# A change to a kernel

A Trainium2 kernel in raw Bass. Each change is traced through the code before it is run; then its result is given, and at the end why.

## The inputs

From the reference program:

~~~python
D_MODEL = 1024
BATCH = 1
SEQ = 256
DEPTH = 1
DEC_BATCH = 8
DEC_SEQ = 1
PAST_LEN = 2048
PAGE_SIZE = 128
N_MEM = 256
CHUNK = 128
A_GROUPS = 4
A_GROUP_DIM = 128
A_WIDTH = A_GROUPS * A_GROUP_DIM
B_PAIRS = ((128, 1), (512, 4), (2048, 16))
B_HEADS_PER_GROUP = 4
B_HEADS = B_HEADS_PER_GROUP * len(B_PAIRS)
B_HEAD_DIM = 64
B_WIDTH = B_HEADS * B_HEAD_DIM
B_OUT = B_HEADS_PER_GROUP * B_HEAD_DIM
BAND_BLOCK = 128
C_HEADS = 4
C_HEAD_DIM = 128
C_WIDTH = C_HEADS * C_HEAD_DIM
N_BRANCH = 3
REL_BUCKETS = 32
REL_MAX_DIST = 2048
N_EXPERTS = 32
TOP_K = 4
D_FF = D_MODEL
SWIGLU_LIMIT = 7.0
SWIGLU_ALPHA = 1.702
MOE_BLOCK = 128
EPS = 1e-6
NEG_INF = -1e30
IN_SPLITS = (B_WIDTH, 2 * B_WIDTH, 3 * B_WIDTH, 3 * B_WIDTH + A_WIDTH, 3 * B_WIDTH + 2 * A_WIDTH, 3 * B_WIDTH + 2 * A_WIDTH + C_WIDTH)
IN_WIDTH = 3 * B_WIDTH + 2 * A_WIDTH + C_WIDTH + N_BRANCH * D_MODEL
kernel_name = 'hybrid_gmlp_dilated_moe_step'
~~~

The reference program's inputs, by name, type and shape:

~~~text
x_prompt: float32 [1, 256, 1024]
x_sample: float32 [8, 1, 1024]
cache_win0_kv: float32 [1, 8, 128, 2, 4, 64]
cache_win1_kv: float32 [1, 8, 512, 2, 4, 64]
cache_win2_kv: float32 [1, 8, 2048, 2, 4, 64]
cache_mem_kv: float32 [1, 8, 256, 2, 4, 128]
mem_prompt: float32 [1, 256, 1024]
rel_bias: float32 [32, 12]
norm_mix: float32 [1, 1024]
norm_mem: float32 [1, 1024]
w_in: float32 [1, 1024, 6912]
ln_v_g: float32 [1, 512]
ln_v_b: float32 [1, 512]
w_spatial: float32 [1, 4, 128, 128]
b_spatial: float32 [1, 4, 128]
w_mem_kv: float32 [1, 1024, 1024]
w_branch_a: float32 [1, 512, 1024]
w_branch_b: float32 [1, 256, 1024]
w_branch_c: float32 [1, 512, 1024]
w_out: float32 [1, 1024, 1024]
norm_ffn: float32 [1, 1024]
w_router: float32 [1, 1024, 32]
b_router: float32 [1, 32]
w_gate_up: float32 [1, 32, 1024, 2048]
b_gate_up: float32 [1, 32, 2048]
w_down: float32 [1, 32, 1024, 1024]
b_down: float32 [1, 32, 1024]
norm_final: float32 [1024]
~~~

## The kernel

This version passes the check below. Parts that the changes do not touch are left out, as marked.

~~~python
import math
from contextlib import ExitStack
import concourse.bass as bass
import numpy as np
from concourse import mybir
F32 = mybir.dt.float32
BF16 = mybir.dt.bfloat16
I32 = mybir.dt.int32
U32 = mybir.dt.uint32
ALU = mybir.AluOpType
ACT = mybir.ActivationFunctionType
AX = mybir.AxisListType
P = 128
D = 1024
KD = D // P
SEQ = 256
NS = 8
NT = SEQ + NS
TILES = ((0, 128), (128, 128), (256, NS))
PAIRS = ((128, 1), (512, 4), (2048, 16))
NG = len(PAIRS)
HPG = 4
NH = NG * HPG
HD = 64
BW = NH * HD
REL_BUCKETS = 32
REL_MAX_DIST = 2048
AG = 4
NM = 256
CH = 4
CD = 128
E = 32
TOPK = 4
EPS = 1e-6
NEG = -1e30
LIMIT = 7.0
ALPHA = 1.702
C_SCALE = 1.0 / math.sqrt(CD)
B_SCALE = 1.0 / math.sqrt(HD)
SLOTS = 64
PASSES = -(-NT // SLOTS)
CHUNKS = KD + KD // 2
ROUND = 2
HALF = NS // 2
VALUE_ROUNDS = {7: 0, 11: 1, 15: 2, 17: 3}
USED = CHUNKS - 2
PAIRED = KD // 2
PARTS = 3
HANK = 384
QO, KO, VO, UO, ZO, CO, GO = 0, BW, 2 * BW, 3 * BW, 3 * BW + 512, 3 * BW + 1024, 3 * BW + 1536
def t5_bucket(dist):
    dist = np.maximum(np.asarray(dist), 0)
    exact = REL_BUCKETS // 2
    ratio = np.log(np.maximum(dist, exact) / exact) / math.log(REL_MAX_DIST / exact)
    large = np.minimum(exact + (ratio * (REL_BUCKETS - exact)).astype(np.int32), REL_BUCKETS - 1)
    return np.where(dist < exact, dist, large).astype(np.int32)
# ... lines 57 to 79 left out
    def cols(w, a, b):
        return w[0, :, a:b].rearrange("(k p) c -> p k c", p=P)
    def whole(w, p):
        return w[0].rearrange("(k p) c -> p k c", p=p)
# ... lines 84 to 92 left out
def schedule():
    s = [("vec",)] + [("memT", k) for k in range(KD)] + [("xn",)] + [("kc", h) for h in range(CH)] + [("xT", k) for k in range(KD)]
    s += [("vc", t) for t in range(2)] + [("kct", t) for t in range(2)]
    s += [("q", m) for m in range(6)] + [("rel", g) for g in range(NG)] + [("sbias",), ("wsp",)] + [("k", m) for m in range(6)]
    s += [("v", t, 0) for t in range(3)] + [("v", t, 1) for t in range(3)]
    s += [("kt", t, n) for t in range(3) for n in range(2)] + [("qc", m) for m in range(4)]
    big = [("zv", t) for t in range(3)] + [("zu", m) for m in range(4)]
    s += [("qs", 0), ("qs", 1), ("qcs",), big[0], ("qrest",), ("vts",), ("qlow",), ("selfb",)]
    big = big[1:]
    for b in range(NS):
        if b == 3:
            s += [("norm_v",)]
        s += [("sk", b), ("skc", b)]
        if b < len(big):
            s += [big[b]]
    s += [("vat",), ("sp", 0), ("sp", 1), ("sp", 2), ("sp", 3), ("slog",)]
    units = [("C", h, t) for t in range(2) for h in range(CH)] + [("B", h, t) for t in range(2) for h in range(HPG)]
    for n in range(len(units) + 2):
        if n < len(units):
            s += [("score", n, units[n])]
        if n < 16:
            s += [("p" if n % 2 == 0 else "g", "a", n // 2)]
        if 1 <= n <= len(units):
            s += [("turn", n - 1, units[n - 1])]
        if n >= 2:
            s += [("mix", n - 2, units[n - 2])]
        if n == 2:
            s += [("stop",)]
# ... lines 121 to 131 left out
            s += [("p", br, m), ("g", br, m)]
    s += [("wos", 0), ("wos", 1), ("wo", 0, 0), ("woz", 0), ("wo", 0, 1), ("woz", 1), ("scale", 0), ("hi", 2), ("hi", 0)]
    s += [("wo", 1, 0), ("xt", 2, 0), ("xt", 0, 0), ("rest", 2), ("wo", 1, 1), ("xt", 0, 1), ("xt", 1, 0), ("scale", 1), ("xt", 1, 1)]
    s += [("rest", 0), ("hi", 1), ("lo", 2), ("rt",), ("rest", 1), ("lg",), ("top",), ("lo", 0), ("lo", 1), ("pos",)]
    return s
ROTATING = {"vec", "wsp", "rel", "sbias", "memT", "kc", "xT", "vc", "kct", "q", "k", "v", "kt", "qc", "qs", "qcs", "vts",
            "selfb", "skc", "zv", "zu", "vat", "sp", "p", "g", "ssum", "svb", "svc", "svbt", "svct", "wos", "wo", "woz", "xt", "rt", "lg", "pos"}
LAST_USE = {("kc", 3): 0, ("vc", 1): 1, ("q", 3): 2, ("k", 1): 3, ("k", 5): 4, ("v", 2, 0): 5, ("v", 2, 1): 6, ("qc", 3): 7,
            ("zv", 2): 8, ("zu", 3): 9}
for _n, _br in enumerate("acb"):
    LAST_USE[("g", _br, 3)] = 10 + 3 * _n
    LAST_USE[("p", _br, 7)] = 11 + 3 * _n
    LAST_USE[("g", _br, 7)] = 12 + 3 * _n
LAST_USE[("wo", 1, 0)] = 19
LAST_USE[("wo", 1, 1)] = 20
NORMED = {2: 0, 0: 1, 1: 2}
ROWS_DONE = {("wo", 0, 0): 1, ("woz", 0): 2, ("wo", 0, 1): 3, ("woz", 1): 4, ("wo", 1, 0): 5, ("wo", 1, 1): 6}
def build(nc, I, C, O):
# ... lines 150 to 155 left out
    with ExitStack() as ctx:
        def sb(name, shape, dt=F32):
            return ctx.enter_context(nc.sbuf_tensor(name, shape, dt))
        def sem(name):
            return ctx.enter_context(nc.semaphore(name))
        weights_at = sb("weights", [P, CHUNKS * 2048])
        scratch = weights_at[:, 0:4 * 2048]
        ring = weights_at[:, 4 * 2048:CHUNKS * 2048]
        def block_view(name, p=P):
            n = block_at[name] % 4
            k = blocks[block_at[name]][1].shape[1]
            c = blocks[block_at[name]][1].shape[2]
            return ring[0:p, n * 4096:n * 4096 + k * c].rearrange("p (k c) -> p k c", k=k)
        def chunk_slot(k):
            return k if k < 4 else 4 + (k - 2) % 8
        def chunk_view(k):
            n = chunk_slot(k)
            return weights_at[:, n * 2048:(n + 1) * 2048]
        kv_b = [scratch[:, n * 1792:n * 1792 + 768].rearrange("p (g c) -> p g c", g=NG) for n in range(2)]
        kv_c = [scratch[:, n * 1792 + 768:(n + 1) * 1792].rearrange("p (t c) -> p t c", t=2) for n in range(2)]
        mixed_s = scratch[0:3 * 32 + HPG, 6656:7424]
        probs = [scratch[:, 3584 + n * 768:3584 + (n + 1) * 768] for n in range(2)]
        probs_t = [scratch[:, 5120 + n * 768:5120 + (n + 1) * 768] for n in range(2)]
        mem_tok = scratch[:, 3584:3584 + 2048].rearrange("p (t c) -> p t c", t=2)
        prod = scratch[:, 6656:6656 + 1024]
        q_parts = scratch[0:PARTS * E, 3584:4224].bitcast(BF16)
        q_mid = scratch[0:NS, 4224:4864].bitcast(BF16)
        q_rest = scratch[0:NS, 4864:6144]
        hT = sb("hT", [P, KD, NT])
        acc = hT
        merged = sb("merged", [P, KD, NT])
        memT = merged[:, :, 0:NM]
        x1 = sb("x1", [P, 3, D])
        hank = x1[:, :, :].rearrange("p t c -> p (t c)").rearrange("p (h k) -> p h k", h=NH)
# ... lines 190 to 207 left out
        ident, triu, before, flip, valid = (sq[:, 0:P], sq[:, P:2 * P], sq[:, 2 * P:3 * P], sq[:, 3 * P:4 * P],
                                            sq[:, 4 * P:4 * P + 3])
        ones = sb("ones", [P, P])
        pick_b = sb("pick_b", [PARTS * E, NS], BF16)
# ... lines 212 to 221 left out
        sels = pair[0:REL_BUCKETS, 0:(NG + 1) * P].rearrange("p (g x) -> p g x", g=NG + 1)
        hrow = scratch[0:HPG, 6656:6656 + NG * HANK].rearrange("p (g x) -> p g x", g=NG)
        stat = sb("stat", [P, 40])
        bn = sb("bn", [P, 3, 6])
        bna = sb("bna", [P, 3, 2])
        flat = merged[:, :, :].rearrange("p k t -> p (k t)")
        qs, slf = flat[0:NS, 0:BW + 512], flat[0:NS, BW + 512:2 * BW + 512]
        sbias = sb("sbias", [P, 2 * NH])
        slog = sb("slog", [NS, NH])
        sdiag = sb("sdiag", [NS, NS, NH])
        samp = sb("samp", [P, NS * NH + NS * 2 * CH])
        sB, sC = samp[:, 0:NS * NH], samp[:, NS * NH:]
        smax = sb("smax", [P, NS * NH + NS * 2 * CH])
# ... lines 235 to 264 left out
        lg = small[:, 0:96].rearrange("p (t e) -> p t e", t=3)
# ... lines 266 to 282 left out
        psum = ctx.enter_context(nc.psum_tensor("psum", [P, 8 * 512], F32))
        bank = [psum[:, n * 512:(n + 1) * 512] for n in range(4)]
        wide = [psum[:, (4 + 2 * n) * 512:(6 + 2 * n) * 512] for n in range(2)]
        p_h, p_hT, p_y, p_x = psum[:, 0:1024], psum[:, 1024:2048].rearrange("p (k s) -> p k s", k=KD), wide[0][:, 0:512], wide[0][:, 512:1024]
        p_a = [[psum[:, n * 512:n * 512 + NT] for n in pair_of] for pair_of in ((2, 3), (6, 7))]
        p_gT = wide[1][:, 0:NT]
        square_out = (wide[1], bT_all, wide[0])
        rel_rows = nc.dram_tensor("rel_rows", [NG, HPG, HANK], F32)
        s_sq, s_vecr, s_wsp, s_rel, s_sels, s_lnw, s_bsp, s_w00 = (sem("in_" + n) for n in (
            "square", "vectors", "wsp", "rel", "sample", "lnw", "bsp", "w00"))
        s_router_in, s_gfin_in, s_brow_in, s_grow_in = sem("in_router"), sem("in_gfin"), sem("in_brow"), sem("in_g_ffn_row")
        s_mem_in = [sem(f"in_mem{t}") for t in range(2)]
        s_x_in, s_xagain = sem("in_x"), sem("in_x_again")
        s_block_in = [sem(f"block_in{n}") for n in range(4)]
# ... lines 297 to 299 left out
        s_taken = [sem(f"taken{n}") for n in range(3)]
        s_done = {n: sem("ready_" + n) for n in (
            "ones", "vec", "wspT", "rel_aug", "hrow", "sbias", "xn", "memn", "memT", "xT", "kcT", "kvc", "q", "k", "v", "ktok", "qc",
            "qs", "vts", "sdiag", "selfb", "sk", "va", "vraw", "uT", "aT", "sexp", "sprob", "parmax", "bs", "cs", "th", "merged",
            "masks", "posm", "bexp", "lgs")}
        s_hstore, s_hank, s_kv_in, s_kv_used, s_out = sem("hankel_stored"), sem("in_hankel"), sem("kv_in"), sem("kv_used"), sem("out")
        s_kvin = [sem(f"kv_in{n}") for n in range(2)]
        s_qzero, s_qhi, s_qrest, s_qmid, s_qlow, s_qspread, s_qread = (
            sem("sample_q_" + n) for n in ("zeroed", "high", "rest", "mid", "low", "spread", "read"))
        s_valin = [sem(f"values_in{n}") for n in range(ROUND)]
        s_smix = sem("sample_mix")
        s_kvout, s_kvcout, s_vaout = sem("out_kv"), sem("out_memkv"), sem("out_chunk_v")
        s_copy = sem("out_shift")
        s_score, s_max, s_exp, s_prob, s_turned, s_pt, s_mixed, s_mixout = (sem("att_" + n) for n in (
            "scores", "max", "exp", "probs", "turned", "probs_t", "mixed", "out"))
# ... lines 315 to 317 left out
        s_dve, s_act = sem("dve_step"), sem("act_step")
# ... lines 319 to 326 left out
        s_finj, s_fin, s_finT = sem("final_turned"), sem("final_rows"), sem("final_added")
        def taken(eng, *s):
            eng.wait_ge(s_taken[job[s] % 3], job[s] // 3 + 1)
        block = ctx.enter_context(nc.Block())
        @block.sync
        def _(sp):
# ... lines 333 to 343 left out
            def shift(g, bs):
                w = PAIRS[g][0]
                if w > 512:
                    src = caches[g][0, bs.start, 1:w].rearrange("w a h c -> (w a h c)").rearrange("(e r x) -> e r x", e=16, r=8)
                    dst = O[6 + g][0, bs.start, 0:w - 1].rearrange("w a h c -> (w a h c)").rearrange("(e r x) -> e r x", e=16, r=8)
                else:
                    src = caches[g][0, bs, 1:w].rearrange("b w a h c -> b (w a h c)").rearrange("b (e x) -> e b x", e=16)
                    dst = O[6 + g][0, bs, 0:w - 1].rearrange("b w a h c -> b (w a h c)").rearrange("b (e x) -> e b x", e=16)
                sp.dma_start(dst, src).then_inc(s_copy, 16)
            for n, (name, src) in enumerate(blocks):
                if n >= 4:
                    sp.wait_ge(s_job, last_job[n - 4])
                sp.dma_start(block_view(name, src.shape[0]), src).then_inc(s_block_in[n % 4], 16)
                if 4 <= n and copies:
                    shift(*copies.pop(0))
                if name == "gc1":
                    sp.wait_ge(s_mixed, 2 * (CH + HPG))
                    sp.dma_start(x1[:, 0:2, :], I["x_prompt"][0].rearrange("(t p) c -> p t c", p=P)).then_inc(s_xagain, 16)
                    sp.dma_start(x1[0:NS, 2, :], I["x_sample"][:, 0, :]).then_inc(s_xagain, 16)
                    sp.wait_ge(s_kvcout, 16)
# ... lines 364 to 367 left out
            def chunk(e, k):
                s = chunk_slot(k)
                if k < KD:
                    src = I["w_gate_up"][0, e, k * P:(k + 1) * P, :]
                    dst = chunk_view(k)
                else:
                    r = (k - KD) * 2 * P
                    src = I["w_down"][0, e, r:r + 2 * P, :].rearrange("(p j) c -> p j c", p=P)
                    dst = chunk_view(k).rearrange("p (j c) -> p j c", j=2)
                sp.dma_start(dst, src).then_inc(s_chunk_in[s], 16)
            def chunk_dyn(e, k):
                s = chunk_slot(k)
                if k < KD:
                    src = I["w_gate_up"][0, bass.ds(e, 1), k * P:(k + 1) * P, :].rearrange("e p c -> p (e c)")
                    dst = chunk_view(k)
                else:
                    r = (k - KD) * 2 * P
                    src = I["w_down"][0, bass.ds(e, 1), r:r + 2 * P, :].rearrange("e (p j) c -> p (e j) c", p=P)
                    dst = chunk_view(k).rearrange("p (j c) -> p j c", j=2)
                sp.dma_start(dst, src).then_inc(s_chunk_in[s], 16)
# ... lines 388 to 394 left out
            def one_expert(n33, n32, e):
                for k in range(CHUNKS):
                    if k == CHUNKS - 1:
                        sp.wait_ge(s_y, n33 + 1)
                    elif k == KD - 1:
                        sp.wait_ge(s_gu, n32 * 2)
                    elif k < KD:
                        sp.wait_ge(s_used, n32 * USED + (k + 1 - USED))
                    else:
                        sp.wait_ge(s_used, n32 * USED + (k - USED))
                    chunk_dyn(e, k)
# ... lines 406 to 422 left out
        def _(pool):
# ... lines 424 to 438 left out
            taken(pool, "rel", NG - 1)
            pool.dma_start(rel_rows[:].rearrange("g h x -> h g x"), hrow).then_inc(s_hstore, 16)
            pool.wait_ge(s_hstore, 16)
            src = bass.AP(rel_rows, 0, [[1, P], [HANK, NH], [1, 2 * P]])
            taken(pool, "xT", KD - 1)
            pool.dma_start(hank, src).then_inc(s_hank, 16)
            nc.gpsimd.memset(q_parts, 0.0).then_inc(s_qzero, 1)
            def stream(a, b, rows_b, rows_c, landed):
                for g, (w, dil) in enumerate(PAIRS):
                    src = caches[g][0, b, :, a].rearrange("(j r) h c -> j r (h c)", r=dil)[:, 0, :]
                    pool.dma_start(rows_b[:, g, :], src).then_inc(landed, 16)
                src = I["cache_mem_kv"][0, b, :, a].rearrange("(t p) h c -> p t (h c)", p=P)
                pool.dma_start(rows_c, src).then_inc(landed, 16)
            def keys(b):
                if b >= 2:
                    pool.wait_ge(s_kv_used, b - 1)
                stream(0, b, kv_b[b % 2], kv_c[b % 2], s_kvin[b % 2])
            def values(b):
                if b < ROUND:
                    pool.wait_ge(s_kv_used, NS - 1 + b)
                else:
                    pool.wait_ge(s_job, job[("svc", b // ROUND - 1)] + 1)
                stream(1, b, kv_b[b % ROUND], kv_c[b % ROUND], s_valin[b % ROUND])
            keys(0)
            keys(1)
            taken(pool, "kct", 1)
            dst = O[5][0, 0].rearrange("(t p) a h c -> p t (a h c)", p=P)
            pool.dma_start(dst, kvc).then_inc(s_kvcout, 16)
            taken(pool, "v", 2, 1)
            taken(pool, "kt", 2, 1)
            for a, rows in ((0, k_tok), (1, v_tok)):
                for g, (w, _) in enumerate(PAIRS):
                    c = slice(g * 256, (g + 1) * 256)
                    first = 0 if w >= SEQ else 1
                    dst = O[2 + g][0, 0, :, a].rearrange("(t p) h c -> p t (h c)", p=P)
                    pool.dma_start(dst, rows[:, first:2, c]).then_inc(s_kvout, 16)
                    pool.dma_start(O[6 + g][0, :, w - 1, a].rearrange("b h c -> b (h c)"), rows[0:NS, 2, c]).then_inc(s_kvout, 16)
            for b in range(2, NS):
                keys(b)
            for b in range(ROUND):
                values(b)
            pool.wait_ge(s_done["va"], 1)
            pool.dma_start(O[9][0, :, 0].rearrange("b g c -> b (g c)"), va[0:NS, 2, :]).then_inc(s_vaout, 16)
            pool.wait_ge(s_done["lgs"], 1)
            nc.gpsimd.partition_all_reduce(smax[:], samp[:], P, bass.bass_isa.ReduceOp.max).then_inc(s_done["parmax"], 1)
            for b in range(ROUND, NS):
                values(b)
            pool.wait_ge(s_job, job[("rt",)] + 1)
            nc.gpsimd.memset(y_tok, 0.0).then_inc(s_yzero, 1)
            nc.gpsimd.memset(acc[:], 0.0).then_inc(s_acczero, 1)
# ... lines 489 to 495 left out
        def _(pe):
            def mm(out, lhsT, rhs, start=True, stop=True, **kw):
                return nc.tensor.matmul(out, lhsT, rhs, start=start, stop=stop, **kw)
            def turn(out, in_, n):
                return nc.tensor.transpose(out, in_, ident[0:n, 0:n])
            landed = set()
            def weights(name):
                n = block_at[name]
                if name not in landed:
                    pe.wait_ge(s_block_in[n % 4], 16 * (n // 4 + 1))
                    landed.add(name)
                return block_view(name, blocks[n][1].shape[0])
            def wide_tile(out, w, m, rhs, kn=KD):
                for k in range(kn):
                    last = mm(out, w[:, k, m * P:(m + 1) * P], rhs[:, k, :], k == 0, k == kn - 1)
                return last
            def row_tile(out, lhs, w, t, n):
                t0, tn = TILES[t]
                for k in range(KD):
                    last = mm(out[0:tn, 0:n], lhs[:, k, t0:t0 + tn], w[:, k, 0:n], k == 0, k == KD - 1)
                return last
            pe.wait_ge(s_sq, 16)
            pe.wait_ge(s_done["ones"], 2)
            for s in steps:
# ... lines 520 to 590 left out
                    taken(pe, "v", 2, 1)
                    for i in range(NH // 2):
                        last = turn(o[:, i * NS:(i + 1) * NS], v_tok[0:NS, 2, i * P:(i + 1) * P], NS)
                elif kind == "selfb":
                    pe.wait_ge(s_done["sdiag"], 1)
                    last = mm(o[:, 0:NS * NH], ones[0:NS, :], sdiag[:].rearrange("p b h -> p (b h)"))
                elif kind == "sk":
                    b, = a
                    if b == 0:
                        pe.wait_ge(s_qmid, 2)
                        pe.wait_ge(s_qlow, 1)
                    if b >= 2:
                        pe.wait_ge(s_qread, b - 1)
                    spread = pick_b[:, b:b + 1].to_broadcast([PARTS * E, P])
                    mm(wide[b % 2][:, 0:512], spread, q_parts[:, 0:512])
                    mm(wide[b % 2][:, 512:BW], spread, q_parts[:, 512:BW]).then_inc(s_qspread, 1)
                elif kind == "skc":
                    last = mm(o, pick_b[:, a[0]:a[0] + 1].to_broadcast([PARTS * E, P]), q_parts[:, BW:BW + 512])
                elif kind == "zv":
                    last = row_tile(o, hT, weights("zv"), a[0], 512)
                elif kind == "zu":
                    last = wide_tile(o[:, 0:NT], weights("zu"), a[0], hT)
                elif kind == "vat":
                    pe.wait_ge(s_done["va"], 1)
# ... lines 615 to 635 left out
                elif kind == "score":
# ... lines 637 to 639 left out
                    if what == "C":
                        mm(wide[0][:, 0:NM], qcT[:, h, t * P:(t + 1) * P], kcT[:, h, :]).then_inc(s_score, 1)
                    else:
                        pe.wait_ge(s_hank, 16)
# ... lines 644 to 701 left out
                elif kind in ("svbt", "svct"):
                    r, = a
                    pe.wait_ge(s_smix, 2 * r + (1 if kind == "svbt" else 2))
                    c0, cn = (0, 2) if kind == "svbt" else (HPG * HD, CH)
                    rows = 32 * (HALF - 1) + HPG
# ... lines 707 to 751 left out
            def gather(count):
                pe.wait_ge(s_p, count)
                for k in range(KD):
                    ks, out = slice(k * P, (k + 1) * P), p_x[:, k * SLOTS:(k + 1) * SLOTS]
                    for t in range(2):
                        for n in range(PARTS):
                            mm(out, xparts[:, n, t, ks], sel_p[:, t, :], t + n == 0, False)
                    last = mm(out, xparts[0:PARTS * E, 0, 2, ks], sel_p[0:PARTS * E, 2, :], False, True)
                last.then_inc(s_gath, 1)
            def scatter(n33, j):
                if j >= 2:
                    pe.wait_ge(s_acc, n33 * KD + 2 * (j - 1))
                cs = slice(j * P, (j + 1) * P)
                mm(p_a[j % 2][0], y_upper[:, cs], gT[0:SLOTS, :])
                mm(p_a[j % 2][1], y_lower[:, cs], gT[SLOTS:2 * SLOTS, :]).then_inc(s_scat, 1)
            def turn_gates():
                for t, (t0, tn) in enumerate(TILES):
                    last = turn(p_gT[:, t0:t0 + tn], sel_g[0:tn, t, :], tn)
                last.then_inc(s_gturn, 1)
            def column_pair(out, stationary, left, right, first, final):
                mm(out[0:SLOTS], stationary, left, first, final, skip_group_check=True)
                return mm(out[SLOTS:2 * SLOTS], stationary, right, first, final, skip_group_check=True)
# ... lines 774 to 849 left out
        def _(dve):
            done = [0]
            def seq(ins):
                done[0] += 1
                ins.then_inc(s_dve, 1)
                dve.wait_ge(s_dve, done[0])
            def rms_scale(r, n, count):
                dve.wait_ge(s_ss, count)
                nc.vector.tensor_scalar(r, r, 1.0 / n, EPS, ALU.mult, ALU.add).then_inc(s_ms, 1)
            V = nc.vector
# ... lines 860 to 870 left out
            for s in steps:
                kind, a = s[0], s[1:]
                if kind in ROTATING:
                    n = job[s]
                    o = bank[n % 3]
                    free = s_taken[n % 3]
                    def ready(n=n):
                        dve.wait_ge(s_job, n + 1)
                    def own(n=n):
                        dve.wait_ge(s_taken[n % 3], n // 3 + 1)
                if kind == "vec":
# ... lines 882 to 884 left out
                elif kind == "wsp":
                    ready()
                    V.tensor_tensor(wspT[:], o.rearrange("p (g i) -> p g i", g=AG),
                                        triu.unsqueeze(1).to_broadcast([P, AG, P]), ALU.mult).then_inc(free, 1)
                    V.tensor_copy(pick_b[:], quarters[0:PARTS * E, 0:NS])
                elif kind == "sbias":
# ... lines 891 to 921 left out
                elif kind in ("qs", "qcs"):
                    c, w = (a[0] * 384, 384) if kind == "qs" else (BW, 512)
                    ready()
                    V.tensor_copy(qs[:, c:c + w], o[0:NS, 0:w]).then_inc(free, 1)
                    own()
                    if kind == "qcs":
                        seq(V.tensor_tensor(slf, qs[:, 0:BW], k_tok[0:NS, 2, :], ALU.mult))
                        seq(V.tensor_reduce(slog[:], slf.rearrange("p (h c) -> p h c", c=HD), AX.X, ALU.add))
                        seq(V.tensor_tensor(slog[:], slog[:], sbias[0:NS, NH:2 * NH], ALU.add))
                        V.tensor_tensor(sdiag[:], ident[0:NS, 0:NS].unsqueeze(2).to_broadcast([NS, NS, NH]),
                                        slog[:].unsqueeze(1).to_broadcast([NS, NS, NH]), ALU.mult).then_inc(s_done["sdiag"], 1)
                elif kind == "qrest":
                    dve.wait_ge(s_qhi, 1)
                    V.tensor_tensor(q_rest, qs, q_parts[0:NS, :], ALU.subtract).then_inc(s_qrest, 1)
                elif kind == "qlow":
                    dve.wait_ge(s_qmid, 1)
                    V.tensor_tensor(q_parts[2 * E:2 * E + NS, :], q_rest, q_mid, ALU.subtract).then_inc(s_qlow, 1)
                elif kind == "vts":
                    ready()
                    V.tensor_copy(vts[:], o[:, 0:NH // 2 * NS].rearrange("p (i b) -> p i b", i=NH // 2)).then_inc(free, 1)
                    own()
                elif kind == "selfb":
                    ready()
                    V.tensor_copy(sself[:], o[:, 0:NS * NH]).then_inc(free, 1)
                    own()
                elif kind == "sk":
                    b, = a
                    dve.wait_ge(s_kvin[b % 2], 64 * (b // 2 + 1))
                    dve.wait_ge(s_qspread, b + 1)
                    V.tensor_tensor(prod[:, 0:BW], kv_b[b % 2].rearrange("p g c -> p (g c)"), wide[b % 2][:, 0:BW], ALU.mult).then_inc(s_qread, 1)
                    dve.wait_ge(s_qread, b + 1)
                    seq(V.tensor_reduce(sB[:, b * NH:(b + 1) * NH], prod[:, 0:BW].rearrange("p (h c) -> p h c", c=HD), AX.X, ALU.add))
                elif kind == "skc":
                    b, = a
                    ready()
                    V.tensor_tensor(prod.rearrange("p (t c) -> p t c", t=2), kv_c[b % 2], o.unsqueeze(1).to_broadcast([P, 2, 512]),
                                        ALU.mult).then_inc(free, 1)
                    own()
                    dve.sem_inc(s_kv_used, 1)
                    seq(V.tensor_reduce(sC[:, b * 8:(b + 1) * 8], prod.rearrange("p (h c) -> p h c", c=CD), AX.X, ALU.add))
                elif kind == "norm_v":
                    taken(dve, "zv", 2)
                    for t, (_, tn) in enumerate(TILES):
                        seq(V.bn_stats(bn[0:tn, t, :], va[0:tn, t, :]))
# ... lines 966 to 977 left out
                elif kind == "vat":
# ... lines 979 to 983 left out
                    V.tensor_tensor(t3, o[:, 0:AG * NS].rearrange("p (g b) -> p g b", g=AG),
                                        w00[:].unsqueeze(2).to_broadcast([P, AG, NS]), ALU.mult).then_inc(free, 1)
                    own()
                    seq(V.tensor_tensor(t3, t3, bsp[:, :, 0:1].to_broadcast([P, AG, NS]), ALU.add))
                    V.tensor_tensor(uT[:, :, SEQ:NT], uT[:, :, SEQ:NT], t3, ALU.mult).then_inc(s_done["aT"], 1)
                elif kind == "sp":
# ... lines 990 to 992 left out
                    V.tensor_tensor(t2, o[:, 0:SEQ].rearrange("p (t i) -> p t i", t=2),
                                        bsp[:, g, :].unsqueeze(1).to_broadcast([P, 2, P]), ALU.add).then_inc(free, 1)
                    own()
                    seq(V.tensor_tensor(uT[:, g, 0:SEQ], uT[:, g, 0:SEQ], tmp[1][:, 0:SEQ], ALU.mult))
# ... lines 997 to 1178 left out
            def count_over():
                n = job[("pos",)]
                seq(V.tensor_reduce(most, bank[n % 3][0:1, 3 * E:4 * E], AX.X, ALU.max))
                V.tensor_copy(over[:], most).then_inc(s_taken[n % 3], 1)
                dve.wait_ge(s_taken[n % 3], n // 3 + 1)
                dve.sem_inc(s_done["posm"], 1)
            def gate_weights():
                dve.wait_ge(s_texp, 1)
                seq(V.tensor_tensor(gw, ex, msk, ALU.mult))
                seq(V.tensor_reduce(gsum, gw, AX.X, ALU.add))
                seq(V.reciprocal(gsum, gsum))
                seq(V.tensor_tensor(gw, gw, gsum.unsqueeze(2).to_broadcast([P, 3, E]), ALU.mult))
                seq(V.tensor_scalar(gws[:], gw, 1.0 / ALPHA, None, ALU.mult))
                seq(V.memset(sel_b, 0.0))
                gate_slots = sel_g.rearrange("p t (a z e) -> p t a z e", a=2, z=2)
                seq(V.memset(sel_g, 0.0))
                V.tensor_copy(gate_slots[:, :, :, 0, :], gw.unsqueeze(2).to_broadcast([P, 3, 2, E])).then_inc(s_pg, 1)
            def select_p(b, e):
                first = iota[:, b * SLOTS:(b + 1) * SLOTS] if isinstance(b, int) else iota[:, bass.ds(b * SLOTS, SLOTS)]
                place = posm[:, :, e:e + 1] if isinstance(e, int) else posm[:, :, bass.ds(e, 1)]
                V.tensor_tensor(sel_p, first.unsqueeze(1).to_broadcast([P, 3, SLOTS]), place.to_broadcast([P, 3, SLOTS]),
                                ALU.is_equal).then_inc(s_p, 1)
            def add_up(n33, j):
                dve.wait_ge(s_scat, n33 * PAIRED + (j + 1))
                for c, part in ((j, 0), (PAIRED + j, 1)):
                    V.tensor_tensor(acc[:, c, :], p_a[j % 2][part], acc[:, c, :], ALU.add).then_inc(s_acc, 1)
# ... lines 1205 to 1245 left out
            for t, (_, tn) in enumerate(TILES):
                dve.wait_ge(s_finj, t + 1)
                V.tensor_tensor(x1[0:tn, t, :], x1[0:tn, t, :], wide[t % 2][0:tn, :], ALU.add).then_inc(s_finT, 1)
            rms_scale(stat[:, 28:31], D, 14)
            dve.wait_ge(s_rt, 6)
# ... lines 1251 to 1256 left out
        def _(act):
            A = nc.scalar
            done = [0]
            def seq(ins):
                done[0] += 1
                ins.then_inc(s_act, 1)
                act.wait_ge(s_act, done[0])
# ... lines 1264 to 1267 left out
            def squares(dst, src, junk):
                A.activation(junk, src, ACT.Square, accum_out=dst).then_inc(s_ss, 1)
# ... lines 1270 to 1281 left out
            for s in steps:
                kind, a = s[0], s[1:]
                if kind in ROTATING:
# ... lines 1285 to 1287 left out
                    def take(out, in_, name, n=n, free=free):
                        act.wait_ge(s_job, n + 1)
                        A.copy(out, in_).then_inc(free, 1)
                if kind == "xn":
                    act.wait_ge(s_ms, 2)
# ... lines 1293 to 1312 left out
                elif kind == "qcs":
                    for x in (("qs", 0), ("qs", 1), ("qcs",)):
                        taken(act, *x)
                    act.wait_ge(s_qzero, 1)
                    A.copy(q_parts[0:NS, :], qs).then_inc(s_qhi, 1)
                elif kind == "qrest":
                    act.wait_ge(s_qrest, 1)
                    A.copy(q_mid, q_rest).then_inc(s_qmid, 1)
                    A.copy(q_parts[E:E + NS, :], q_rest).then_inc(s_qmid, 1)
                elif kind in ("svb", "svc"):
                    c, w = (0, HPG * HD) if kind == "svb" else (HPG * HD, CH * CD)
                    act.wait_ge(s_job, n + 1)
                    if kind == "svb" and a[0] == 2:
                        taken(act, "svct", 0)
                    at = slice(64 * (a[0] % 2), 64 * (a[0] % 2) + 32 * (ROUND - 1) + HPG)
                    A.copy(mixed_s[at, c:c + w], o[at, 0:w]).then_inc(free, 1)
                    if a[0] % 2 == 1:
                        act.wait_ge(free, n // 3 + 1)
# ... lines 1331 to 1355 left out
                elif kind == "turn":
# ... lines 1357 to 1359 left out
                    if n2 >= 2:
                        act.wait_ge(s_mixed, n2 - 1)
                    A.copy(probs_t[n2 % 2][:, 0:w], wide[1][:, 0:w]).then_inc(s_pt, 1)
                elif kind == "g":
                    br_, m = a
# ... lines 1365 to 1369 left out
                elif kind == "wos":
                    act.wait_ge(s_job, n + 1)
                    act.wait_ge(s_bias, 1)
                    A.copy(sample_part[:, a[0], :], o).then_inc(free, 1)
                elif kind in ("wo", "woz"):
                    t, n2 = a if kind == "wo" else (2, a[0])
# ... lines 1376 to 1379 left out
                elif kind == "xt":
                    t, n2 = a
                    t0, tn = TILES[t]
                    if n2 == 1:
                        act.wait_ge(s_job, n + 1)
                        A.copy(rowsT[:, 4:8, t0:t0 + tn], o.rearrange("p (k t) -> p k t", t=tn)).then_inc(free, 1)
                elif kind == "scale":
                    g, = a
# ... lines 1388 to 1396 left out
                elif kind == "rest":
# ... lines 1398 to 1400 left out
                    if t == 2:
                        A.copy(xparts[E:E + NS, 0, 2, :], xr[0:NS, 2, :])
                    A.copy(xparts[0:tn, 1, t, :], xr[0:tn, t, :]).then_inc(s_xmid, 1)
                elif kind == "rt":
                    act.wait_ge(s_job, n + 1)
                    A.copy(lgT[:], o[:, 0:NT]).then_inc(free, 1)
                elif kind == "bias":
                    act.wait_ge(s_brow_in, 16)
                    act.wait_ge(s_vaout, 16)
                    mid = flat_qk.bitcast(BF16)[0:E, 0:2 * D]
                    A.copy(bias[0:E, 0:2 * D], brow).then_inc(s_bhi, 1)
                    act.wait_ge(s_bres, 1)
                    A.copy(mid, brow).then_inc(s_bmid, 1)
                    A.copy(bias[E:2 * E, 0:2 * D], brow).then_inc(s_bmid, 1)
                elif kind == "top":
                    act.wait_ge(s_tmax, 1)
                    A.activation(ex, ex, ACT.Exp).then_inc(s_texp, 1)
                    act.dma_start(gfin, I["norm_final"].rearrange("(a d) -> a d", a=1).to_broadcast([P, D])).then_inc(s_gfin_in, 16)
            def take_x(n33):
                act.wait_ge(s_gath, n33 + 1)
                A.copy(xg, p_x.rearrange("p (k s) -> p k s", k=KD)).then_inc(s_xf, 1)
            def take_gates(n32):
                act.wait_ge(s_gturn, n32 + 1)
                A.copy(gT, p_gT).then_inc(s_gT, 1)
# ... lines 1425 to 1451 left out
_INS = ["x_prompt", "x_sample", "cache_win0_kv", "cache_win1_kv", "cache_win2_kv", "cache_mem_kv", "mem_prompt", "rel_bias", "norm_mix",
        "norm_mem", "w_in", "ln_v_g", "ln_v_b", "w_spatial", "b_spatial", "w_mem_kv", "w_branch_a", "w_branch_b", "w_branch_c", "w_out",
        "norm_ffn", "w_router", "b_router", "w_gate_up", "b_gate_up", "w_down", "b_down", "norm_final"]
_OUTS = [(1, SEQ, D), (NS, 1, D), (1, 1, 128, 2, HPG, HD), (1, 1, 256, 2, HPG, HD), (1, 1, 256, 2, HPG, HD), (1, 1, NM, 2, CH, CD),
         (1, NS, 128, 2, HPG, HD), (1, NS, 512, 2, HPG, HD), (1, NS, 2048, 2, HPG, HD), (1, NS, 1, AG, 128)]
def kernel(**inputs):
# ... lines 1458 to 1461 left out
    for name in _INS:
        a = np.ascontiguousarray(inputs[name])
        arrays[f"in_{name}"] = a
        ins[name] = nc.dram_tensor(f"in_{name}", a.shape, mybir.dt.from_np(a.dtype), kind="ExternalInput").ap()
    for name, a in shape_constants().items():
        arrays[f"const_{name}"] = a
        consts[name] = nc.dram_tensor(f"const_{name}", a.shape, F32, kind="ExternalInput").ap()
    outs = [nc.dram_tensor(f"out_{i}", shape, F32, kind="ExternalOutput").ap() for i, shape in enumerate(_OUTS)]
# ... lines 1470 to 1473 left out
~~~

## The check

Each version is built for the chip and then run in the instruction-level simulator with its race detector on. The run must end, and the outputs must be finite and agree with the reference within bounds. A version can fail by a data race, a semaphore race, a deadlock, NaN or inf, wrong values, a read of memory that it has not written, or a refusal by the build. The simulator fills memory that was never written with NaN and refuses most reads of bytes that still belong to an earlier tile.

## Change 1, to the kernel above

~~~diff
--- before.py
+++ after.py
@@ -41,6 +41,7 @@
 PASSES = -(-NT // SLOTS)
 CHUNKS = KD + KD // 2
 ROUND = 2
+KEYS = 3
 HALF = NS // 2
 VALUE_ROUNDS = {7: 0, 11: 1, 15: 2, 17: 3}
 USED = CHUNKS - 2
@@ -99,12 +100,12 @@
     big = [("zv", t) for t in range(3)] + [("zu", m) for m in range(4)]
     s += [("qs", 0), ("qs", 1), ("qcs",), big[0], ("qrest",), ("vts",), ("qlow",), ("selfb",)]
     big = big[1:]
-    for b in range(NS):
-        if b == 3:
+    s += [("sk", 0), ("sk", 1)]
+    for b in range(2, NS):
+        s += [big[b - 2], ("sk", b), ("sdot", b - 2)]
+        if b == 5:
             s += [("norm_v",)]
-        s += [("sk", b), ("skc", b)]
-        if b < len(big):
-            s += [big[b]]
+    s += [("sdot", NS - 2), ("sdot", NS - 1)]
     s += [("vat",), ("sp", 0), ("sp", 1), ("sp", 2), ("sp", 3), ("slog",)]
     units = [("C", h, t) for t in range(2) for h in range(CH)] + [("B", h, t) for t in range(2) for h in range(HPG)]
     for n in range(len(units) + 2):
@@ -135,7 +136,7 @@
     s += [("rest", 0), ("hi", 1), ("lo", 2), ("rt",), ("rest", 1), ("lg",), ("top",), ("lo", 0), ("lo", 1), ("pos",)]
     return s
 ROTATING = {"vec", "wsp", "rel", "sbias", "memT", "kc", "xT", "vc", "kct", "q", "k", "v", "kt", "qc", "qs", "qcs", "vts",
-            "selfb", "skc", "zv", "zu", "vat", "sp", "p", "g", "ssum", "svb", "svc", "svbt", "svct", "wos", "wo", "woz", "xt", "rt", "lg", "pos"}
+            "selfb", "zv", "zu", "vat", "sp", "p", "g", "ssum", "svb", "svc", "svbt", "svct", "wos", "wo", "woz", "xt", "rt", "lg", "pos"}
 LAST_USE = {("kc", 3): 0, ("vc", 1): 1, ("q", 3): 2, ("k", 1): 3, ("k", 5): 4, ("v", 2, 0): 5, ("v", 2, 1): 6, ("qc", 3): 7,
             ("zv", 2): 8, ("zu", 3): 9}
 for _n, _br in enumerate("acb"):
@@ -180,7 +181,7 @@
         prod = scratch[:, 6656:6656 + 1024]
         q_parts = scratch[0:PARTS * E, 3584:4224].bitcast(BF16)
         q_mid = scratch[0:NS, 4224:4864].bitcast(BF16)
-        q_rest = scratch[0:NS, 4864:6144]
+        qs, slf = scratch[0:NS, 4864:6144], prod[0:NS, 0:BW]
         hT = sb("hT", [P, KD, NT])
         acc = hT
         merged = sb("merged", [P, KD, NT])
@@ -225,7 +226,8 @@
         bn = sb("bn", [P, 3, 6])
         bna = sb("bna", [P, 3, 2])
         flat = merged[:, :, :].rearrange("p k t -> p (k t)")
-        qs, slf = flat[0:NS, 0:BW + 512], flat[0:NS, BW + 512:2 * BW + 512]
+        kv_b.append(flat[:, 0:768].rearrange("p (g c) -> p g c", g=NG))
+        kv_c.append(flat[:, 768:1792].rearrange("p (t c) -> p t c", t=2))
         sbias = sb("sbias", [P, 2 * NH])
         slog = sb("slog", [NS, NH])
         sdiag = sb("sdiag", [NS, NS, NH])
@@ -287,6 +289,8 @@
         p_a = [[psum[:, n * 512:n * 512 + NT] for n in pair_of] for pair_of in ((2, 3), (6, 7))]
         p_gT = wide[1][:, 0:NT]
         square_out = (wide[1], bT_all, wide[0])
+        spread_b = [w[:, 0:BW] for w in wide]
+        spread_c = [bank[3].rearrange("p (i c) -> p i c", i=2), psum[:, 4 * 512:].rearrange("p (i c) -> p i c", i=2)[:, :, BW:BW + 256]]
         rel_rows = nc.dram_tensor("rel_rows", [NG, HPG, HANK], F32)
         s_sq, s_vecr, s_wsp, s_rel, s_sels, s_lnw, s_bsp, s_w00 = (sem("in_" + n) for n in (
             "square", "vectors", "wsp", "rel", "sample", "lnw", "bsp", "w00"))
@@ -303,7 +307,7 @@
             "qs", "vts", "sdiag", "selfb", "sk", "va", "vraw", "uT", "aT", "sexp", "sprob", "parmax", "bs", "cs", "th", "merged",
             "masks", "posm", "bexp", "lgs")}
         s_hstore, s_hank, s_kv_in, s_kv_used, s_out = sem("hankel_stored"), sem("in_hankel"), sem("kv_in"), sem("kv_used"), sem("out")
-        s_kvin = [sem(f"kv_in{n}") for n in range(2)]
+        s_kvin = [sem(f"kv_in{n}") for n in range(KEYS)]
         s_qzero, s_qhi, s_qrest, s_qmid, s_qlow, s_qspread, s_qread = (
             sem("sample_q_" + n) for n in ("zeroed", "high", "rest", "mid", "low", "spread", "read"))
         s_valin = [sem(f"values_in{n}") for n in range(ROUND)]
@@ -354,7 +358,7 @@
                 if n >= 4:
                     sp.wait_ge(s_job, last_job[n - 4])
                 sp.dma_start(block_view(name, src.shape[0]), src).then_inc(s_block_in[n % 4], 16)
-                if 4 <= n and copies:
+                if (4 <= n < 8 or 13 <= n) and copies:
                     shift(*copies.pop(0))
                 if name == "gc1":
                     sp.wait_ge(s_mixed, 2 * (CH + HPG))
@@ -450,17 +454,18 @@
                 src = I["cache_mem_kv"][0, b, :, a].rearrange("(t p) h c -> p t (h c)", p=P)
                 pool.dma_start(rows_c, src).then_inc(landed, 16)
             def keys(b):
-                if b >= 2:
-                    pool.wait_ge(s_kv_used, b - 1)
-                stream(0, b, kv_b[b % 2], kv_c[b % 2], s_kvin[b % 2])
+                if b >= KEYS:
+                    pool.wait_ge(s_kv_used, b - KEYS + 1)
+                stream(0, b, kv_b[b % KEYS], kv_c[b % KEYS], s_kvin[b % KEYS])
             def values(b):
                 if b < ROUND:
                     pool.wait_ge(s_kv_used, NS - 1 + b)
                 else:
                     pool.wait_ge(s_job, job[("svc", b // ROUND - 1)] + 1)
                 stream(1, b, kv_b[b % ROUND], kv_c[b % ROUND], s_valin[b % ROUND])
-            keys(0)
-            keys(1)
+            taken(pool, "vc", 1)
+            for b in range(KEYS):
+                keys(b)
             taken(pool, "kct", 1)
             dst = O[5][0, 0].rearrange("(t p) a h c -> p t (a h c)", p=P)
             pool.dma_start(dst, kvc).then_inc(s_kvcout, 16)
@@ -473,7 +478,7 @@
                     dst = O[2 + g][0, 0, :, a].rearrange("(t p) h c -> p t (h c)", p=P)
                     pool.dma_start(dst, rows[:, first:2, c]).then_inc(s_kvout, 16)
                     pool.dma_start(O[6 + g][0, :, w - 1, a].rearrange("b h c -> b (h c)"), rows[0:NS, 2, c]).then_inc(s_kvout, 16)
-            for b in range(2, NS):
+            for b in range(KEYS, NS):
                 keys(b)
             for b in range(ROUND):
                 values(b)
@@ -599,13 +604,15 @@
                     if b == 0:
                         pe.wait_ge(s_qmid, 2)
                         pe.wait_ge(s_qlow, 1)
+                    spread = pick_b[:, b:b + 1].to_broadcast([PARTS * E, P])
                     if b >= 2:
-                        pe.wait_ge(s_qread, b - 1)
-                    spread = pick_b[:, b:b + 1].to_broadcast([PARTS * E, P])
-                    mm(wide[b % 2][:, 0:512], spread, q_parts[:, 0:512])
-                    mm(wide[b % 2][:, 512:BW], spread, q_parts[:, 512:BW]).then_inc(s_qspread, 1)
-                elif kind == "skc":
-                    last = mm(o, pick_b[:, a[0]:a[0] + 1].to_broadcast([PARTS * E, P]), q_parts[:, BW:BW + 512])
+                        pe.wait_ge(s_qread, 2 * (b - 2) + 1)
+                    mm(spread_b[b % 2][:, 0:512], spread, q_parts[:, 0:512])
+                    mm(spread_b[b % 2][:, 512:BW], spread, q_parts[:, 512:BW]).then_inc(s_qspread, 1)
+                    if b >= 2:
+                        pe.wait_ge(s_qread, 2 * (b - 2) + 2)
+                    mm(spread_c[b % 2][:, 0, :], spread, q_parts[:, BW:BW + 256])
+                    mm(spread_c[b % 2][:, 1, :], spread, q_parts[:, BW + 256:BW + 512]).then_inc(s_qspread, 1)
                 elif kind == "zv":
                     last = row_tile(o, hT, weights("zv"), a[0], 512)
                 elif kind == "zu":
@@ -932,10 +939,10 @@
                                         slog[:].unsqueeze(1).to_broadcast([NS, NS, NH]), ALU.mult).then_inc(s_done["sdiag"], 1)
                 elif kind == "qrest":
                     dve.wait_ge(s_qhi, 1)
-                    V.tensor_tensor(q_rest, qs, q_parts[0:NS, :], ALU.subtract).then_inc(s_qrest, 1)
+                    V.tensor_tensor(qs, qs, q_parts[0:NS, :], ALU.subtract).then_inc(s_qrest, 1)
                 elif kind == "qlow":
                     dve.wait_ge(s_qmid, 1)
-                    V.tensor_tensor(q_parts[2 * E:2 * E + NS, :], q_rest, q_mid, ALU.subtract).then_inc(s_qlow, 1)
+                    V.tensor_tensor(q_parts[2 * E:2 * E + NS, :], qs, q_mid, ALU.subtract).then_inc(s_qlow, 1)
                 elif kind == "vts":
                     ready()
                     V.tensor_copy(vts[:], o[:, 0:NH // 2 * NS].rearrange("p (i b) -> p i b", i=NH // 2)).then_inc(free, 1)
@@ -944,19 +951,17 @@
                     ready()
                     V.tensor_copy(sself[:], o[:, 0:NS * NH]).then_inc(free, 1)
                     own()
-                elif kind == "sk":
+                elif kind == "sdot":
                     b, = a
-                    dve.wait_ge(s_kvin[b % 2], 64 * (b // 2 + 1))
-                    dve.wait_ge(s_qspread, b + 1)
-                    V.tensor_tensor(prod[:, 0:BW], kv_b[b % 2].rearrange("p g c -> p (g c)"), wide[b % 2][:, 0:BW], ALU.mult).then_inc(s_qread, 1)
-                    dve.wait_ge(s_qread, b + 1)
+                    dve.wait_ge(s_kvin[b % KEYS], 64 * (b // KEYS + 1))
+                    dve.wait_ge(s_qspread, 2 * b + 1)
+                    V.tensor_tensor(prod[:, 0:BW], kv_b[b % KEYS].rearrange("p g c -> p (g c)"), spread_b[b % 2], ALU.mult).then_inc(s_qread, 1)
+                    dve.wait_ge(s_qread, 2 * b + 1)
                     seq(V.tensor_reduce(sB[:, b * NH:(b + 1) * NH], prod[:, 0:BW].rearrange("p (h c) -> p h c", c=HD), AX.X, ALU.add))
-                elif kind == "skc":
-                    b, = a
-                    ready()
-                    V.tensor_tensor(prod.rearrange("p (t c) -> p t c", t=2), kv_c[b % 2], o.unsqueeze(1).to_broadcast([P, 2, 512]),
-                                        ALU.mult).then_inc(free, 1)
-                    own()
+                    dve.wait_ge(s_qspread, 2 * b + 2)
+                    V.tensor_tensor(prod.rearrange("p (t i c) -> p t i c", t=2, i=2), kv_c[b % KEYS].rearrange("p t (i c) -> p t i c", i=2),
+                                    spread_c[b % 2].unsqueeze(1).to_broadcast([P, 2, 2, 256]), ALU.mult).then_inc(s_qread, 1)
+                    dve.wait_ge(s_qread, 2 * b + 2)
                     dve.sem_inc(s_kv_used, 1)
                     seq(V.tensor_reduce(sC[:, b * 8:(b + 1) * 8], prod.rearrange("p (h c) -> p h c", c=CD), AX.X, ALU.add))
                 elif kind == "norm_v":
@@ -1317,8 +1322,8 @@
                     A.copy(q_parts[0:NS, :], qs).then_inc(s_qhi, 1)
                 elif kind == "qrest":
                     act.wait_ge(s_qrest, 1)
-                    A.copy(q_mid, q_rest).then_inc(s_qmid, 1)
-                    A.copy(q_parts[E:E + NS, :], q_rest).then_inc(s_qmid, 1)
+                    A.copy(q_mid, qs).then_inc(s_qmid, 1)
+                    A.copy(q_parts[E:E + NS, :], qs).then_inc(s_qmid, 1)
                 elif kind in ("svb", "svc"):
                     c, w = (0, HPG * HD) if kind == "svb" else (HPG * HD, CH * CD)
                     act.wait_ge(s_job, n + 1)
~~~

### Trace

1. Hunks in order.
- `KEYS = 3` is a new constant.
- `schedule`: `skc` goes. PE runs sk0, sk1, then for b=2..7 `big[b-2]`, `sk b`, `sdot b-2`. `norm_v` follows b=5, and sdot6 and sdot7 come last.
- `ROTATING` loses `skc`, so those jobs leave banks 0..2.
- `q_rest` goes. `qs` moves to scratch[0:8, 4864:6144] and `slf` to `prod[0:NS, 0:BW]`, columns 6656:7424.
- A third key buffer sits in `flat` 0:1792 (merged).
- `spread_b` and `spread_c` are new PSUM views.
- `s_kvin` grows to three semaphores, and the shift gating changes.
- Pool: key slots are taken mod 3, with `taken(pool, "vc", 1)` before the first.
- PE: four matmuls and two `s_qspread` increments per b.
- DVE: `qs` is subtracted in place, and `sdot` replaces `sk`/`skc`. ACT reads `qs`.

2. Key slots. Keys 0, 1, 2 go to slots 0, 1, 2. Key 3 waits `s_kv_used` >= 1, which follows both products of sdot0; key 7 waits 5, which is sdot4, the last user of slot 1. Four DMAs of 16 give 64 per use, and `64 * (b // KEYS + 1)` gives 64, 128, 192 for b=0, 3, 6. `values(0)` waits 7 (sdot6, slot 0) and `values(1)` waits 8 (sdot7, slot 1). The counts agree.

3. Does key 2 in `flat` overwrite live memT? The flat width is 8*264 = 2112, so 1792 fits. memT feeds kc and vc; kc precedes vc on PE, and `taken(pool, "vc", 1)` waits for the last vc product to be evacuated. The old `qs`/`slf` no longer live there. That wait closes this, though the lines that read memT are left out, as are other aliases of `flat`.

4. `qs` at 4864:6144. mem_tok spans 3584:5632, and its PE turns (memT jobs) precede the qs job that DVE waits for. q_parts ends at 4224 and q_mid at 4864, so neither of these two overlaps it. The in-place subtract waits `s_qhi`, after ACT read qs; `slf` was computed earlier by `seq`. ACT then waits `s_qrest`, and qlow waits `s_qmid` >= 1 and only reads qs. This holds.

5. `slf` on `prod`: who else owns columns 6656 up? `hrow` is scratch[0:4, 6656:7808]. Pool issues `dma_start(rel_rows..., hrow).then_inc(s_hstore, 16)`, which reads those bytes. Is the DVE write `seq(V.tensor_tensor(slf, ...))` at qcs ordered after that read?
- Previously the first write of prod was at sk0, behind `s_kvin[0]`, whose DMAs Pool issues after `pool.wait_ge(s_hstore, 16)`.
- Now the write is at qcs. DVE has waited `s_job` for qcs and its own `s_taken`. The PE turn for qcs needs evacuations only up to three jobs back.
- Pool's later signal `s_qzero` is waited by ACT inside its qcs branch, and DVE picks that up only through `s_qhi` at `qrest`, after slf is written.
- `s_hstore` has one printed wait, on Pool.
- No printed edge orders the DMA's read of partitions 0..3, columns 6656:7424 before the DVE write. DVE steps between rel and qs are partly left out, so an edge there cannot be excluded; the printed lines give none.

6. PSUM geometry. spread_b[0] covers bank 4 and bank 5 columns 0:256. spread_b[1] covers bank 6 and bank 7 columns 0:256. spread_c[0] is bank 3. For spread_c[1], `psum[:, 4*512:]` is 2048 wide, split as i=2, c=1024; columns 768:1024 give bank 5 columns 256:512 and bank 7 columns 256:512. Bytes are disjoint, and each matmul stays in one bank. Bank 5, however, serves both parities.

7. Can PE write bank 5 while DVE reads it? The Trainium skill's PSUM page says TensorE writing and VectorE reading one bank and quadrant collide even at disjoint columns, and must be ordered by bank.
- First trip: sk1 writes spread_c[1] with no qread wait. sdot0 reads spread_b[0] after `s_qspread` >= 1, which is sk0's B part only. A DVE evacuation of `big[0]` would order it, but the zv evacuation is left out.
- Middle, b=3: the C write waits `s_qread` >= 4 (sdot1's C product), while sdot2 B waits only for 5 spreads. Again only a big job between them might order the pair.
- Last: sk7 is the final sk, with no job between it and sdot6. sk7's C matmuls wait `s_qread` >= 12, then write banks 5 and 7. sdot6 B reads bank 5 columns 0:256 after `s_qspread` >= 13, the B part of sk6. sk7's C increment is number 16, which sdot6 never awaits.
- After increment 12, DVE does one `seq` reduce, then sdot6 B. PE does its two C matmuls beside that. Duration may separate them; no semaphore does.

8. Does accumulation state suffer? Each matmul is a lone start/stop group, and first_mm clears bits, not data. Nothing accumulates, so values stay.

9. Spread reuse and deadlock. sk2's B waits qread 1 and its C waits 2; sdot0 needs spreads 1 and 2 from sk0. sdot1 needs 3 and 4 from sk1. sk7 needs 11 and 12 from sdot5, which needs spreads 11 and 12 from sk5. No cycle. norm_v comes after zv 2, which is at b=3.

10. Later PE use of the wide banks. vat and sp0..sp3 are evacuated by DVE after sdot7, and sp3 needs sp0's evacuation through the three-bank rotation, so score 0 is ordered after sdot7. This closes without the left-out score lines.

11. Operands. The C product is [P, 2, 2, 256] on all sides with one PSUM input, legal on VectorE. The pick_b broadcast is unchanged. The 16 spread increments are all reached. The shift gate offers n=4..7 and n>=13; the list of copies is left out.

12. Weighing. Counts, values and liveness hold. Two accesses lack an ordering edge in the printed lines: the slf write over hrow while its store DMA may read, met first, and sk7's C write to bank 5 against sdot6's read of it. The first holds unless an unseen DVE wait covers it; the second follows from fully printed lines but depends on the detector treating a bank as the unit or on overlap in time. The forecast is a data race, with a pass as the main alternative.

Verdict before the run: it fails with a data race (chance of passing: 35 in 100).

### Result

The version failed with a data race.

~~~text
RaceCondition: Single-core race (core 0)
WRITE(weights) without proper synchronization with prior op READ(weights) that updates hankel_stored to 16, but this WRITE only waited on hankel_stored >= 0. The prior op is SDMA packets on SWDGE queue 0 (qPoolDynamic) engines 0,1,2,3 (#10 on engine 0).
Prior Instruction I-397 :  PL DMACopy wait:S[taken0]>=12 out=[dt.float32@rel_rows_set:[[384, 4], [1536, 3], [1, 384]]] in=[dt.float32@weights_set+6656:[[24576, 4], [384, 3], [1, 384]]] queue=qPoolDynamic mode=Copy oob_is_err=True cce_op=AluOpType.bypass single_packet=False ant_dge_precooked=False  update:S[hankel_stored]+=16
Current Instruction I-2586 : DVE TensorTensor wait:S[taken0]>=21 out=[dt.float32@weights_set+6656:[[24576, 8], [1, 768]]] in=[dt.float32@weights_set+4864:[[24576, 8], [1, 768]], dt.float32@kvt_set+1536:[[4608, 8], [1, 768]]] op=AluOpType.mult  update:S[dve_step]++1
~~~

## Trying a fix

Step 5 found this. I-397 is the `hrow` store raising `hankel_stored` to 16; I-2586 is the `slf` multiply at column 6656, which waited on `hankel_stored` for 0 only. The relocation of `slf` into `prod` set it off. DVE needs the store's full count before that multiply.

~~~diff
--- before.py
+++ after.py
@@ -933,4 +933,5 @@
                     own()
                     if kind == "qcs":
+                        dve.wait_ge(s_hstore, 16)
                         seq(V.tensor_tensor(slf, qs[:, 0:BW], k_tok[0:NS, 2, :], ALU.mult))
                         seq(V.tensor_reduce(slog[:], slf.rearrange("p (h c) -> p h c", c=HD), AX.X, ALU.add))
~~~

The wait for 16 orders the multiply, and every later write of `prod` on DVE, behind the store's last read. Pool issues the store once the `rel` jobs are taken, which the schedule puts before `qcs`, so the printed lines show no cycle. No count or space changes. The main risk is step 7's sharing of bank 5 between parities, which stays and may be reported next if the detector works by bank; left-out aliases of `flat` are a smaller one. A pass is more likely. Chance of passing: 68 in 100.

The patched version failed with a data race.

~~~text
PsumBankConflict: PSUM bank conflict (core 0): DVE READ(psum) and the earlier PE WRITE(psum) both use PSUM bank 5, partitions 0-31, and nothing orders them: the earlier instruction is PE instruction #334 and engine DVE is only synchronized with PE instructions through #329. Two engines may not access one 2048-byte PSUM bank within the same 32-partition quadrant at the same time, reads included and whether or not their bytes overlap (here partitions 0-127 on PE and 0-127 on DVE): the bank is one single-ported RAM per partition and the hardware does not arbitrate. On trn2 the NEFF runs to completion and NRT reports TRAINIUM_NC_ERROR_TYPE_PSUM_COLLISION (NRT_EXEC_COMPLETED_WITH_ERR, code 1004), a colliding read can return corrupted data and a colliding Activation or DVE write is mostly dropped; measured for every pairing of a PE write, an Activation read or write and a DVE read or write in one block, clean across quadrants and across banks. Order the two with a semaphore wait, or put them on different banks. (neuron-cc's scheduler fences such pairs, in a pass concourse does not run; Til
~~~

### A second try, on top of the first

The first race is gone; the bank 5 sharing of step 7, which the first try left, now shows, earlier than `sk7`. The message is cut after "Til". PE #334 fits `sk1`'s first C matmul: #329 is then `sk0`'s second B matmul, whose increment lets `sdot0` read bank 5, and #330 to #333 are `sk0`'s C pair and `sk1`'s B pair. The `zv` evacuation between is likely ACT's. The new `spread_c[1]` puts C of odd samples into banks 5 and 7 beside both B spreads. B and C for two samples fill five banks exactly, so one bank must be shared: B at columns 2048:2816 and 2816:3584 with C in banks 3 and 7 leaves only bank 5. There, each B read must follow the next sample's B write, and PE's existing wait keeps the write after that behind the read.

~~~diff
--- before.py
+++ after.py
@@ -290,6 +290,6 @@
         p_gT = wide[1][:, 0:NT]
         square_out = (wide[1], bT_all, wide[0])
-        spread_b = [w[:, 0:BW] for w in wide]
-        spread_c = [bank[3].rearrange("p (i c) -> p i c", i=2), psum[:, 4 * 512:].rearrange("p (i c) -> p i c", i=2)[:, :, BW:BW + 256]]
+        spread_b = [psum[:, 4 * 512 + n * BW:4 * 512 + (n + 1) * BW] for n in range(2)]
+        spread_c = [psum[:, n * 512:(n + 1) * 512].rearrange("p (i c) -> p i c", i=2) for n in (3, 7)]
         rel_rows = nc.dram_tensor("rel_rows", [NG, HPG, HANK], F32)
         s_sq, s_vecr, s_wsp, s_rel, s_sels, s_lnw, s_bsp, s_w00 = (sem("in_" + n) for n in (
@@ -608,6 +608,7 @@
                     if b >= 2:
                         pe.wait_ge(s_qread, 2 * (b - 2) + 1)
-                    mm(spread_b[b % 2][:, 0:512], spread, q_parts[:, 0:512])
-                    mm(spread_b[b % 2][:, 512:BW], spread, q_parts[:, 512:BW]).then_inc(s_qspread, 1)
+                    cut = 512 if b % 2 == 0 else 256
+                    mm(spread_b[b % 2][:, 0:cut], spread, q_parts[:, 0:cut])
+                    mm(spread_b[b % 2][:, cut:BW], spread, q_parts[:, cut:BW]).then_inc(s_qspread, 1)
                     if b >= 2:
                         pe.wait_ge(s_qread, 2 * (b - 2) + 2)
@@ -956,5 +957,5 @@
                     b, = a
                     dve.wait_ge(s_kvin[b % KEYS], 64 * (b // KEYS + 1))
-                    dve.wait_ge(s_qspread, 2 * b + 1)
+                    dve.wait_ge(s_qspread, min(2 * b + 3, 2 * NS - 1))
                     V.tensor_tensor(prod[:, 0:BW], kv_b[b % KEYS].rearrange("p g c -> p (g c)"), spread_b[b % 2], ALU.mult).then_inc(s_qread, 1)
                     dve.wait_ge(s_qread, 2 * b + 1)
~~~

Bank 5 now runs write 0, write 1, read 0, write 2, read 1 and so on, each step after write 1 behind a semaphore. The waits peak at 15 for B and 16 for C, both reached; `sk` of b + 1 needs only reads of b - 1, so there is no cycle. The cuts at 512 and 256 keep each matmul in one bank. Banks 4, 6, 3 and 7 each serve one parity. What remains is a hidden fault in `flat` or in the copies to the outputs. Chance of passing: 76 in 100.

The patched version passed the check.

The run bears out the full-count wait and the new bank layout with its waits; the first try ran the wait alone and its race went, but no run tested a hunk of the second try alone, and the patched version was not run on a chip. The patch cures both faults and keeps three key slots and double buffering. It gives up starting `sdot` b before `sk` b + 1 has written its B part. "Each B read must follow the next sample's B write" overstates: the reverse order is safe too, without B double buffering. That ACT evacuates `zv` was a flagged guess.

## Why change 1 failed

Two rules decide the case. A compute engine may overwrite a DMA's source only after the DMA's completion count is reached: the DMA page of the Trainium skill says that only the full 16 shows that the transfer has finished. In the passing kernel `slf` lay in `flat`, and the first write of `prod`, at `sk` 0, was behind `s_kvin[0]`, whose DMAs Pool issued after its own `pool.wait_ge(s_hstore, 16)`. At `qcs` that chain does not yet reach DVE.

The second is the PSUM page's rule: a PE write and a DVE read of one bank and quadrant need an order even where their columns are disjoint. Before the change the C parts used the rotating banks 0 to 2, and each parity's B part had two wide banks of its own, guarded by `s_qread`.

A chip could be harmed by both. A late store would carry `slf` products into `rel_rows` and so into the prompt bias; many jobs lie between, so an actual overlap is unlikely but not excluded. A bank collision raises an error and can corrupt the data read.

The trace in hindsight. The forecast was right. Step 5 decided the first failure, and its result settles that step's doubt about left-out DVE lines: none held an edge. Step 7 found the second, and its first trip is the one that the run reported: no `big` job ordered that pair. The run also settles step 12's doubt about the detector, which takes one bank within a 32-partition quadrant as its unit.

One count is false: step 12 says that two accesses lack an ordering edge, but the printed lines leave more. The B part of `sk` 7 waits only for `s_qread` 11, the B product of `sdot` 5, and then writes bank 7 columns 0:256, while the C product of `sdot` 5 may still read bank 7 columns 256:512. `sk` 3 with `sdot` 1 and `sk` 5 with `sdot` 3 have the same gap. Step 7 looked only at bank 5, and there only at C writes against B reads. The B part of `sk` 4 waits for `s_qread` 5, the B product of `sdot` 2, but the C product of `sdot` 3 may still be to come and reads bank 5.

No message names these gaps or the pair of `sk` 7 and `sdot` 6. The patched version lacks them all: C parts keep to banks 3 and 7, and no B part touches either. Step 10's bank rotation rested on left-out lines. Step 1 lists `sdot` among the steps that PE runs; it is work of DVE, and PE runs only the `sk` and `big` steps there.

To carry over. When a scratch operand moves onto bytes that a DMA reads as its source, check that the new first writer, where it is a compute engine, is ordered, directly or through a chain, behind that DMA's completion; an order that protected a later first writer need not cover an earlier one. When PSUM views are packed, list every reader and writer per bank and 32-partition quadrant, and order each pair on different engines even where the columns are disjoint.
